# A change to a kernel

A Trainium2 kernel in Tile for eight cores. Each change is traced through the code before it is run; then its result is given, and at the end why.

## The inputs

From the reference program:

~~~python
D_MODEL = 1024
BATCH = 1
SEQ = 512
DEPTH = 1
ATTN_HEAD_DIM = 64
ATTN_Q_HEADS = 16
ATTN_KV_HEADS = 2
ATTN_GROUP = ATTN_Q_HEADS // ATTN_KV_HEADS
ATTN_WIDTH = ATTN_Q_HEADS * ATTN_HEAD_DIM
ATTN_KV_WIDTH = ATTN_KV_HEADS * ATTN_HEAD_DIM
WINDOW = 128
ATTN_BLOCK = 128
HGRN_EXPAND = 128
HGRN_HEADS = D_MODEL // HGRN_EXPAND
HGRN_K = HGRN_EXPAND
HGRN_V = D_MODEL // HGRN_HEADS
HGRN_KEY_WIDTH = HGRN_HEADS * HGRN_K
HGRN_WIDTH = HGRN_HEADS * HGRN_V
CHUNK = 64
FFN_HIDDEN = -(-(8 * D_MODEL) // (3 * 256)) * 256
EPS = 1e-6
NEG_INF = -1e30
IN_SPLITS = (ATTN_WIDTH, ATTN_KV_WIDTH, ATTN_KV_WIDTH,
             HGRN_KEY_WIDTH, HGRN_KEY_WIDTH, HGRN_WIDTH, HGRN_WIDTH,
             D_MODEL, D_MODEL)
IN_WIDTH = sum(IN_SPLITS)
kernel_name = "hybrid_swa_sink_hgrn2_gated_block"
_drawn_inputs = setup_float32
def setup_float32(seed: int = 0) -> dict:
    key = jax.random.key(0)
    ks = jax.random.split(key, 20)
    D, F = D_MODEL, FFN_HIDDEN
    nrm = lambda k, shape, fan_in: jax.random.normal(k, shape, jnp.float32) * fan_in ** -0.5
    gain = lambda k, shape: 1.0 + 0.05 * jax.random.normal(k, shape, jnp.float32)
    return {
        "x": jax.random.normal(ks[0], (BATCH, SEQ, D), jnp.float32),
        "norm_mix_g": gain(ks[1], (DEPTH, D)),
        "w_in": nrm(ks[2], (DEPTH, D, IN_WIDTH), D),
        "b_in": 0.01 * jax.random.normal(ks[3], (DEPTH, IN_WIDTH), jnp.float32),
        "attn_sinks": 0.5 * jax.random.normal(ks[4], (DEPTH, ATTN_Q_HEADS), jnp.float32),
        "hgrn_lb_logits": gain(ks[5], (DEPTH + 1, HGRN_KEY_WIDTH)),
        "hgrn_norm_g": gain(ks[6], (DEPTH, HGRN_WIDTH)),
        "w_branch_attn": nrm(ks[7], (DEPTH, ATTN_WIDTH, D), ATTN_WIDTH),
        "w_branch_hgrn": nrm(ks[8], (DEPTH, HGRN_WIDTH, D), HGRN_WIDTH),
        "w_out": nrm(ks[9], (DEPTH, D, D), D),
        "norm_ffn_g": gain(ks[10], (DEPTH, D)),
        "w_ffn_gate": nrm(ks[11], (DEPTH, D, F), D),
        "w_ffn_up": nrm(ks[12], (DEPTH, D, F), D),
        "w_ffn_down": nrm(ks[13], (DEPTH, F, D), F),
        "norm_final_g": gain(ks[14], (D,)),
    }
def setup_float32(seed=0):
    import zlib
    import numpy as np
    out = dict(_drawn_inputs(seed))
    spreads = {}
    factors = {'b_in': 5.456, 'attn_sinks': 8.0, 'hgrn_lb_logits': 8.0, 'hgrn_norm_g': 3.5}
    for name, (base, spread) in spreads.items():
        noise = np.random.default_rng([zlib.crc32(name.encode()), seed]).standard_normal(out[name].shape)
        drawn = base * np.exp(spread * noise) if base else spread * noise
        out[name] = __import__('jax').numpy.asarray(drawn.astype(out[name].dtype))
    for name, factor in factors.items():
        out[name] = (out[name] * factor).astype(out[name].dtype)
    return out
def setup_inputs():
    return {k: jnp.asarray(v).astype(jnp.bfloat16) for k, v in setup_float32(0).items()}
~~~

## The kernel

This version passes the check below.

~~~python
from concourse import mybir
import concourse.bass as bass
BF = mybir.dt.bfloat16
F32 = mybir.dt.float32
U8 = mybir.dt.uint8
ACTF = mybir.ActivationFunctionType
OP = mybir.AluOpType
AX = mybir.AxisListType
EPS = 1e-6
LNEXP = "natural_log_exp_and_others"
NEG = -1e30
def input_shard_spec():
    ax = ("core_a", "core_b", "hbm")
    return {
        "w_ffn_gate": (None, None, ax),
        "w_ffn_up": (None, None, ax),
        "w_ffn_down": (None, ax, None),
        "hgrn_lb_logits": (None, ax),
        "hgrn_norm_g": (None, ax),
        "attn_sinks": (None, ax),
        "norm_ffn_g": (None, ax),
    }
def kernel(tc, ins, outs):
    nc = tc.nc
    V, S, P, T = nc.vector, nc.scalar, nc.gpsimd, nc.tensor
    G = [list(range(8))]
    ET = mybir.EngineType
    with (
        tc.sbuf_pool(name="sb", bufs=1) as sb,
        tc.sbuf_pool(name="wk", bufs=2) as wk,
        tc.psum_pool(name="psA", bufs=6) as psA,
        tc.psum_pool(name="psB", bufs=2) as psB,
        tc.manual_schedule(engines={ET.Activation, ET.PE, ET.DVE, ET.Pool}),
    ):
        def mm_tile(name, shape=(128, 512)):
            return psA.tile(list(shape), F32, name=name, tag="mm")
        def tp_tile(name):
            return psB.tile([128, 1024], BF, name=name, tag="tp")
        pidg = nc.gpsimd.partition_id()
        xt = [sb.tile([128, 1152], BF, name=f"x{t}", tag=f"x{t}") for t in range(4)]
        xv = ins["x"][0].rearrange("(t p) d -> t p d", p=128)
        for t in range(4):
            nc.sync.dma_start(out=xt[t][:, 0:1024], in_=xv[t])
        pid = nc.sync.partition_id()
        bin_ = ins["b_in"]
        kvo = pidg // 4 * 64
        ident = sb.tile([128, 128], BF, name="ident")
        P.memset(ident[:], 0.0)
        P.affine_select(out=ident[:], in_=ident[:], compare_op=OP.not_equal, fill=1.0, base=0,
                        pattern=[[-1, 128]], channel_multiplier=1)
        rows1 = sb.tile([8, 128], BF, name="rows1")
        rows = sb.tile([11, 128], BF, name="rows")
        rowF = sb.tile([1, 128], BF, name="rowF")
        S.preload_act_table_set(LNEXP)
        S.dma_start(out=rows1[:], in_=ins["norm_mix_g"][0].rearrange("(k p) -> k p", p=128))
        S.dma_start(out=rows[9:11, :], in_=ins["hgrn_lb_logits"][:, :])
        S.dma_start(out=rows[8:9, :], in_=ins["hgrn_norm_g"][:, :])
        b6 = bin_[0, 1280:7424].rearrange("(j c) -> j c", c=1024)
        P.dma_start(out=rows[0:6, :], in_=b6[:, bass.ds(pidg * 128, 128)])
        P.dma_start(out=rows[6:7, :], in_=bin_[:, bass.ds(pidg * 128, 128)])
        P.dma_start(out=rows[7:8, :].rearrange("p (a c) -> p a c", a=2),
                    in_=bin_[:, 1024:1280].rearrange("p (a c) -> p a c", a=2)[:, :, bass.ds(kvo, 64)])
        bv = sb.tile([128, 128], BF, name="bv")
        P.dma_start(out=bv[:], in_=bin_[:, bass.ds(pidg * 128 + 3328, 128)].to_broadcast([128, 128]))
        sinks = sb.tile([128, 2], BF, name="sinks")
        wi = ins["w_in"][0].rearrange("(k p) e -> p k e", p=128)
        def wslice(name, off):
            t = sb.tile([128, 8, 128], BF, name=name, tag=name)
            nc.sync.dma_start(out=t[:], in_=wi[:, :, bass.ds(pid * 128 + off, 128)])
            return t
        def colslice(name, src):
            t = sb.tile([128, 8, 128], BF, name=name)
            nc.sync.dma_start(out=t[:], in_=ins[src][0].rearrange("(k p) e -> p k e", p=128)[:, :, bass.ds(pid * 128, 128)])
            return t
        w_hf = wslice("w_hf", 2304)
        w_hq = wslice("w_hq", 1280)
        nc.sync.dma_start(out=sinks[:], in_=ins["attn_sinks"][:, :].to_broadcast([128, 2]))
        w_v = wslice("w_v", 3328)
        w_aq = wslice("w_aq", 0)
        w_hg = wslice("w_hg", 4352)
        w_kv = sb.tile([128, 8, 2, 128], BF, name="w_kv", tag="w_kv")
        nc.sync.dma_start(out=w_kv[:], in_=wi[:, :, 1024:1280].rearrange("p k (a c) -> p k a c", a=2))
        nc.sync.dma_start(out=rowF[:], in_=ins["norm_ffn_g"][:, :])
        w_gb = wslice("w_gb", 6400)
        w_ga = wslice("w_ga", 5376)
        w_bh = colslice("w_bh", "w_branch_hgrn")
        w_ba = colslice("w_ba", "w_branch_attn")
        xc = sb.tile([128, 4, 128], BF, name="xc")
        nc.sync.dma_start(out=xc[:], in_=ins["x"][0].rearrange("(t p) d -> p t d", p=128)[:, :, bass.ds(pid * 128, 128)])
        w_o = colslice("w_o", "w_out")
        w_g = sb.tile([128, 8, 352], BF, name="w_g")
        w_u = sb.tile([128, 8, 352], BF, name="w_u")
        w_d = sb.tile([128, 3, 1024], BF, name="w_d")
        gfin = sb.tile([128, 256], BF, name="gfin")
        nc.sync.dma_start(out=w_g[:], in_=ins["w_ffn_gate"][0].rearrange("(k p) e -> p k e", p=128))
        nc.sync.dma_start(out=w_u[:], in_=ins["w_ffn_up"][0].rearrange("(k p) e -> p k e", p=128))
        nc.sync.dma_start(out=gfin[:], in_=ins["norm_final_g"][:].rearrange("(j f) -> j f", j=4)
                          .unsqueeze(0).to_broadcast([32, 4, 256]))
        warm = sb.tile([128, 512], BF, name="warm")
        V.memset(warm[:], 0.0)
        eps = sb.tile([128, 1], F32, name="eps")
        V.memset(eps[:], EPS)
        wps = mm_tile("wps")
        for i in range(5):
            T.matmul(wps[:], lhsT=warm[:, 0:128], rhs=warm[:], start=True, stop=True)
        kz = sb.tile([128, 2, 512], BF, name="kz", tag="kz")
        V.memset(kz[:], 0.0)
        ones_m = sb.tile([128, 128], BF, name="ones_m")
        V.memset(ones_m[:], 1.0)
        oneD = sb.tile([128, 128], BF, name="oneD")
        V.memset(oneD[:], 1.0 / 128)
        pidv = nc.vector.partition_id()
        kvg = pidg // 4 * 64
        rmask = sb.tile([128, 8, 64], F32, name="rmask")
        P.memset(rmask[:], 1.0)
        P.memset(rmask[:, :, 0:1], 0.0)
        aT = sb.tile([128, 4, 128], BF, name="aT")
        P.memset(aT[:], 0.0)
        cm = sb.tile([128, 128], BF, name="cm")
        P.memset(cm[:], 1.0)
        P.affine_select(out=cm[:], in_=cm[:], compare_op=OP.is_ge, fill=0.0, base=0,
                        pattern=[[1, 128]], channel_multiplier=-1)
        P.memset(cm[0:64, 64:128], 0.0)
        cmu = sb.tile([128, 4, 128], U8, name="cmu")
        P.tensor_copy(cmu[:], cm[:].unsqueeze(1).to_broadcast([128, 4, 128]))
        amask = sb.tile([128, 2, 256], BF, name="amask")
        P.memset(amask[:], 0.0)
        P.affine_select(out=amask[:], in_=amask[:], compare_op=OP.is_ge, fill=NEG, base=-1,
                        pattern=[[0, 2], [1, 256]], channel_multiplier=-1)
        P.affine_select(out=amask[:], in_=amask[:], compare_op=OP.is_ge, fill=NEG, base=128,
                        pattern=[[0, 2], [-1, 256]], channel_multiplier=1)
        amask0 = sb.tile([128, 2, 160], BF, name="amask0")
        P.memset(amask0[:], NEG)
        P.tensor_copy(amask0[:, :, 32:160], amask[:, :, 128:256])
        pp = {n: sb.tile([128, 2, 256], BF, name=f"pp{n}") for n in range(4)}
        P.memset(pp[0][:, :, 0:96], 0.0)
        g1 = sb.tile([128, 8], F32, name="g1")
        uT = sb.tile([128, 8, 512], BF, name="uT")
        ssq = sb.tile([128, 4], F32, name="ssq")
        rst = sb.tile([128, 4], F32, name="rst")
        dg = sb.tile([128, 4, 128], BF, name="dg")
        rb = sb.tile([128, 512], F32, name="rb")
        rbb = sb.tile([128, 512], BF, name="rbb")
        vec1_ps = mm_tile("vec_ps")
        T.matmul(vec1_ps[:, 0:8], lhsT=rows1[:], rhs=ident[0:8, 0:8], start=True, stop=True)
        tpx = [(psB if q < 2 else psA).tile([128, 2, 512], BF, name="tpx", tag="tp" if q < 2 else "mm")
               for q in range(4)]
        def sq(eng, t):
            j = wk.tile([128, 1024], BF, name="j")
            if eng is S:
                S.activation(j[:], xt[t][:, 0:1024], ACTF.Square, accum_out=ssq[:, t:t + 1])
            else:
                V.scalar_tensor_tensor(j[:], xt[t][:, 0:1024], 1.0, xt[t][:, 0:1024], OP.mult, OP.mult,
                                       accum_out=ssq[:, t:t + 1])
        def xT(t):
            for k in KORD:
                T.transpose(tpx[k // 2][:, k % 2, 128 * t:128 * t + 128], xt[t][:, 128 * k:128 * k + 128], ident[:])
        def evac(k, eng):
            if eng is S:
                S.activation(uT[:, k, :], tpx[k // 2][:, k % 2, :], ACTF.Copy, scale=g1[:, k:k + 1])
            else:
                V.tensor_scalar(uT[:, k, :], tpx[k // 2][:, k % 2, :], g1[:, k:k + 1], None, OP.mult)
        KORD = (2, 3, 0, 1, 6, 7, 4, 5)
        KHF = (2, 3, 0, 1, 6, 7, 4, 5)
        sq(S, 0)
        V.tensor_copy(g1[:], vec1_ps[:, 0:8])
        sq(V, 1)
        sq(S, 2)
        sq(V, 3)
        for t in range(4):
            xT(t)
        vec_ps = mm_tile("vec_ps")
        T.matmul(vec_ps[:, 0:11], lhsT=rows[:], rhs=ident[0:11, 0:11], start=True, stop=True)
        evac(2, S)
        evac(3, S)
        evac(0, V)
        evac(1, V)
        S.activation(rst[:], ssq[:], ACTF.Ln, bias=eps[:], scale=1.0 / 1024)
        S.activation(rst[:], rst[:], ACTF.Exp, scale=-0.5)
        for t in range(4):
            V.tensor_scalar(dg[:, t, :], ident[:], rst[:, t:t + 1], None, OP.mult)
        evac(4, V)
        evac(6, S)
        evac(7, S)
        evac(5, V)
        vec = sb.tile([128, 11], F32, name="vec")
        V.tensor_copy(vec[:], vec_ps[:, 0:11])
        dd = sb.tile([128, 2], F32, name="dd")
        V.tensor_tensor(dd[:, 0:1], vec[:, 9:10], vec[:, 10:11], OP.subtract)
        V.tensor_tensor(dd[:, 1:2], vec[:, 10:11], vec[:, 9:10], OP.subtract)
        p_hf = mm_tile("p_hf")
        rb_ps = mm_tile("rb_ps")
        for i, k in enumerate(KHF):
            T.matmul(p_hf[:], lhsT=w_hf[:, k, :], rhs=uT[:, k, :], start=(i == 0), stop=(i == 7))
            if i == 4:
                for t in range(4):
                    T.matmul(rb_ps[:, 128 * t:128 * t + 128], lhsT=ones_m[:], rhs=dg[:, t, :], start=True, stop=True)
        S.activation(rb[:], rb_ps[:], ACTF.Copy)
        lbs = sb.tile([128, 2], F32, name="lbs")
        S.activation(rbb[:], rb_ps[:], ACTF.Copy)
        S.activation(dd[:], dd[:], ACTF.Exp, scale=-1.0)
        S.activation(dd[:], dd[:], ACTF.Ln, bias=1.0)
        S.activation(lbs[:], dd[:], ACTF.Exp, scale=-1.0)
        lb, omlb = lbs[:, 0:1], lbs[:, 1:2]
        b_hq = vec[:, 0:1]
        b_aq, b_k = vec[:, 6:7], vec[:, 7:8]
        nvec = sb.tile([128, 6], F32, name="nvec")
        V.tensor_scalar(nvec[:], vec[:, 0:6], -1.0, None, OP.mult)
        def sigmoid(out, e, src, neg_bias):
            S.activation(e, src, ACTF.Exp, bias=neg_bias, scale=-1.0)
            S.activation(e, e, ACTF.Ln, bias=1.0)
            S.activation(out, e, ACTF.Exp, scale=-1.0)
        uNt = [sb.tile([128, 1152], BF, name=f"un{q}", tag=f"x{q}") for q in range(4)]
        uN = [uNt[k // 2][:, 512 * (k % 2):512 * (k % 2) + 512] for k in range(8)]
        nomlb = sb.tile([128, 1], F32, name="nomlb")
        t_hf = sb.tile([128, 512], F32, name="t_hf", tag="b")
        V.tensor_tensor(t_hf[:], p_hf[:], rb[:], OP.mult)
        P.tensor_tensor(uN[6], uT[:, 6, :], rbb[:], OP.mult)
        P.tensor_tensor(uN[7], uT[:, 7, :], rbb[:], OP.mult)
        p_hq = mm_tile("p_hq")
        for k in range(8):
            T.matmul(p_hq[:], lhsT=w_hq[:, k, :], rhs=uT[:, k, :], start=(k == 0), stop=(k == 7))
        sig = sb.tile([128, 512], F32, name="sig", tag="sig")
        sigmoid(sig[:], t_hf[:], t_hf[:], nvec[:, 1:2])
        V.tensor_scalar(nomlb[:], omlb, -1.0, None, OP.mult)
        for k in range(4):
            V.tensor_tensor(uN[k], uT[:, k, :], rbb[:], OP.mult)
        logf = sb.tile([128, 512], F32, name="logf", tag="logf")
        S.activation(logf[:], sig[:], ACTF.Ln, bias=lb, scale=omlb)
        kk_ = sb.tile([128, 512], BF, name="kk", tag="kk")
        P.tensor_scalar(kk_[:], sig[:], nomlb[:], omlb, OP.mult, OP.add)
        t_hq = sb.tile([128, 512], F32, name="t_hq", tag="d")
        V.tensor_tensor(t_hq[:], p_hq[:], rb[:], OP.mult)
        sq_ = sb.tile([128, 512], F32, name="sq", tag="sq")
        sigmoid(sq_[:], sq_[:], t_hq[:], nvec[:, 0:1])
        V.tensor_tensor(uN[4], uT[:, 4, :], rbb[:], OP.mult)
        V.tensor_tensor(uN[5], uT[:, 5, :], rbb[:], OP.mult)
        def proj(name, w, ks=range(8), ps=None):
            if ps is None:
                ps = mm_tile(name)
            for k in ks:
                T.matmul(ps[:], lhsT=w(k), rhs=uN[k], start=(k == 0), stop=(k == 7))
            return ps
        p_vh = mm_tile("p_vh")
        for t in range(4):
            for k in range(8):
                T.matmul(p_vh[:, 128 * t:128 * t + 128], lhsT=uT[:, k, 128 * t:128 * t + 128], rhs=w_v[:, k, :],
                         start=(k == 0), stop=(k == 7))
        vh = sb.tile([128, 4, 128], BF, name="vh")
        def vh_cp(t):
            V.scalar_tensor_tensor(vh[:, t, :], p_vh[:, 128 * t:128 * t + 128], rst[:, t:t + 1], bv[:],
                                   OP.mult, OP.add)
        b = sb.tile([128, 512], F32, name="b", tag="b")
        V.tensor_tensor_scan(b[:], rmask[:].rearrange("p a c -> p (a c)"), logf[:], 0.0, OP.mult, OP.add)
        b3 = b[:].rearrange("p (c s) -> p c s", s=64)
        d = sb.tile([128, 8, 64], F32, name="dd_", tag="kz2")
        V.tensor_tensor(d[:], b3, b3[:, :, 31:32].to_broadcast([128, 8, 64]), OP.subtract)
        df = d[:].rearrange("p c s -> p (c s)")
        al = sb.tile([128, 7], F32, name="al")
        V.tensor_tensor(al[:].unsqueeze(2), d[:, 0:7, 63:64], b3[:, 1:8, 31:32], OP.add)
        E1 = sb.tile([128, 512], BF, name="E1", tag="E1")
        E2 = sb.tile([128, 512], BF, name="E2", tag="E2")
        S.activation(E2[:], df, ACTF.Exp, scale=-1.0)
        S.activation(E1[:], df, ACTF.Exp)
        S.activation(al[:], al[:], ACTF.Exp)
        kt = sb.tile([128, 512], BF, name="kt")
        qt = sb.tile([128, 512], BF, name="qt")
        qs = sb.tile([128, 512], BF, name="qs", tag="qs")
        V.scalar_tensor_tensor(qs[:], t_hq[:], b_hq, sq_[:], OP.add, OP.mult)
        V.tensor_tensor(kt[:], kk_[:], E2[:], OP.mult)
        vh_cp(0)
        w_k = sb.tile([128, 8, 2, 64], BF, name="w_k", tag="w_k")
        P.tensor_copy(w_k[:, :, 0, :], w_kv[:, :, 0, bass.ds(kvg, 64)])
        P.tensor_copy(w_k[:, :, 1, :], w_kv[:, :, 1, bass.ds(kvg, 64)])
        for am in (amask, amask0):
            P.tensor_scalar(am[:, :, 0], sinks[:], 8.0, None, OP.mult)
        p_aq = proj("p_aq", lambda k: w_aq[:, k, :])
        wk_ = lambda k: w_k[:, k, :, :].rearrange("p a c -> p (a c)")
        w_hg_ = lambda k: w_hg[:, k, :]
        p_hg = proj("p_hg", w_hg_, range(3))
        kTt = sb.tile([128, 4, 128], BF, name="kTt")
        tp = tp_tile("tpk")
        for p in range(4):
            T.transpose(tp[:, 128 * p:128 * p + 128], kt[:, 128 * p:128 * p + 128], ident[:])
        V.tensor_copy(kTt[:].rearrange("p a c -> p (a c)"), tp[:, 0:512])
        for t in range(1, 4):
            vh_cp(t)
        V.tensor_tensor(qt[:], qs[:], E1[:], OP.mult)
        proj("p_hg", w_hg_, range(3, 8), p_hg)
        qa = sb.tile([128, 512], BF, name="qa")
        S.activation(qa[:], p_aq[:], ACTF.Identity, bias=b_aq)
        va = sb.tile([128, 4, 64], BF, name="va")
        vp = sb.tile([128, 3, 64], BF, name="vp")
        vT = sb.tile([64, 512], BF, name="vT")
        selj = sb.tile([128, 4, 16, 4], BF, name="selj")
        bsum = sb.tile([128, 32, 4], F32, name="bsum")
        idf = sb.tile([128, 16], F32, name="idf")
        i4 = sb.tile([128, 32], F32, name="i4")
        sg = sb.tile([128, 512], BF, name="sg")
        gF = sb.tile([128, 1], F32, name="gF")
        ya_t = sb.tile([128, 512], BF, name="ya_t")
        yh = sb.tile([128, 512], BF, name="yh")
        t1 = sb.tile([128, 512], F32, name="t1", tag="sq")
        sga = sb.tile([128, 512], BF, name="sga")
        sgb = sb.tile([128, 512], BF, name="sgb")
        St = sb.tile([128, 7, 128], BF, name="St")
        Tc = sb.tile([128, 7, 128], F32, name="Tc")
        py, po, U, sc, pT, tpps = {}, {}, {}, {}, {}, {}
        def a_score(n):
            k0 = 32 if n == 0 else 1
            nk = 160 if n == 0 else 256
            pss = mm_tile("pss")
            s_ = pss[:, 0:2 * nk].rearrange("p (h k) -> p h k", h=2)
            am = amask0 if n == 0 else amask
            T.matmul(s_[:, :, 0:k0], lhsT=ident[:], rhs=am[:, :, 0:k0], start=True, stop=True)
            T.matmul(s_[:, :, k0:nk], lhsT=ident[:], rhs=am[:, :, k0:nk], start=True, stop=False)
            T.matmul(s_[:, :, k0:nk], lhsT=qa[:, 128 * n:128 * n + 128],
                     rhs=kz[:, :, 128 * (n + 1) - nk + k0:128 * (n + 1)], start=False, stop=True)
            sc[n] = s_
        def a_exp(n):
            nk = 160 if n == 0 else 256
            mx = wk.tile([128, 2], F32, name="mx", bufs=4)
            V.tensor_reduce(mx[:], sc[n], AX.X, OP.max)
            nm = wk.tile([128, 2], F32, name="nm", bufs=4)
            V.tensor_scalar(nm[:], mx[:], -0.125, None, OP.mult)
            for hd in range(2):
                S.activation(pp[n][:, hd, 256 - nk:256], sc[n][:, hd, :], ACTF.Exp, bias=nm[:, hd:hd + 1], scale=0.125)
        def a_tr(n, eng=None, copy=True):
            tpp = tpps[n] = tp_tile("tpp")
            for hd in range(2):
                for kb in range(2):
                    T.transpose(tpp[:, 256 * hd + 128 * kb:256 * hd + 128 * kb + 128],
                                pp[n][:, hd, 128 * kb:128 * kb + 128], ident[:])
            if copy:
                a_tc(n)
        def a_tc(n):
            pT[n] = wk.tile([128, 2, 2, 128], BF, name="pT", bufs=4)
            V.tensor_copy(pT[n][:].rearrange("p a b c -> p (a b c)"), tpps[n][:, 0:512])
        def a_pv(n):
            h, i0 = n // 2, 128 * (n % 2)
            if n % 2 == 0:
                py[h] = mm_tile("py")
            for c0, blocks in ((0, [(va[:, n, :], 1)] + ([(vp[:, n - 1, :], 0)] if n > 0 else [])),
                               (256, [(ones_m[:, 0:64], 1), (ones_m[:, 0:64], 0)])):
                for i, (w_, kb) in enumerate(blocks):
                    for hd in range(2):
                        T.matmul(py[h][64 * hd:64 * hd + 64, c0 + i0:c0 + i0 + 128], lhsT=w_, rhs=pT[n][:, hd, kb, :],
                                 start=(i == 0), stop=(i == len(blocks) - 1))
        def a_norm(h, f=None, *a):
            rl = wk.tile([128, 256], F32, name="rl")
            S.activation(rl[:], py[h][:, 256:512], ACTF.Ln)
            if f is not None:
                f(*a)
            S.activation(rl[:], rl[:], ACTF.Exp, scale=-1.0)
            V.tensor_tensor(ya_t[:, 256 * h:256 * h + 256], py[h][:, 0:256], rl[:], OP.mult)
        def v_t():
            S.activation(vT[:], p_k[64:128, :], ACTF.Identity, bias=b_k[64:128, :])
            tpv = tp_tile("tpv")
            for t in range(4):
                T.transpose(tpv[:, 64 * t:64 * t + 64], vT[:, 128 * t:128 * t + 128], ident[0:64, 0:64])
            return tpv
        def v_cp(tpv):
            V.tensor_copy(va[:].rearrange("p t c -> p (t c)"), tpv[:, 0:256])
            P.tensor_copy(vp[:], va[:, 0:3])
            P.memset(vp[0:1], 0.0)
        def u_mm():
            U[0], U[1] = mm_tile("U"), mm_tile("U")
            for p in range(4):
                for e in range(2):
                    T.matmul(U[e][:, 128 * p:128 * p + 128], lhsT=kTt[64 * e:64 * e + 64, p, :],
                             rhs=vh[64 * e:64 * e + 64, p, :], start=True, stop=True)
        def state(c):
            uc = U[c % 2][:, 128 * (c // 2):128 * (c // 2) + 128]
            if c == 0:
                V.tensor_copy(Tc[:, 0, :], uc)
            else:
                V.scalar_tensor_tensor(Tc[:, c, :], Tc[:, c - 1, :], al[:, c - 1:c], uc, OP.mult, OP.add)
        def state_s(c):
            if c % 2:
                P.tensor_scalar(St[:, c, :], Tc[:, c, :], al[:, c:c + 1], None, OP.mult)
                return
            S.activation(St[:, c, :], Tc[:, c, :], ACTF.Copy, scale=al[:, c:c + 1])
        osq, lr = {}, {}
        def h_out(h):
            po[h] = mm_tile("po")
            for p in (2 * h, 2 * h + 1):
                o0 = 128 * (p % 2)
                T.matmul(po[h][:, o0:o0 + 128], lhsT=vh[:, p, :], rhs=aT[:, p, :], start=True, stop=False)
                for e in range(2):
                    c = 2 * p + e
                    if c == 0:
                        continue
                    T.matmul(po[h][:, o0 + 64 * e:o0 + 64 * e + 64], lhsT=St[:, c - 1, :],
                             rhs=qt[:, 64 * c:64 * c + 64], start=False, stop=(e == 1))
            osq[h] = wk.tile([128, 256], BF, name="osq")
            S.activation(osq[h][:], po[h][:, 0:256], ACTF.Square)
        pms = {}
        def h_stat1m(h):
            pms[h] = psB.tile([128, 512], F32, name="pm", tag="tp")
            T.matmul(pms[h][:, 0:256], lhsT=oneD[:], rhs=osq[h][:], start=True, stop=True)
        def h_stat1a(h):
            lr[h] = wk.tile([128, 256], F32, name="lr")
            S.activation(lr[h][:], pms[h][:, 0:256], ACTF.Ln, bias=eps[:])
            S.activation(lr[h][:], lr[h][:], ACTF.Exp, scale=-0.5)
        def t1_(h):
            sl = slice(256 * h, 256 * h + 256)
            V.scalar_tensor_tensor(t1[:, sl], po[h][:, 0:256], vec[:, 8:9], lr[h][:], OP.mult, OP.mult)
        def yh_(h):
            sl = slice(256 * h, 256 * h + 256)
            P.tensor_tensor(yh[:, sl], t1[:, sl], sg[:, sl], OP.mult)
        Ya = [sb.tile([128, 8, 256], BF, name=f"Ya{h}") for h in range(2)]
        Yh = [sb.tile([128, 8, 256], BF, name=f"Yh{h}") for h in range(2)]
        Mg = [sb.tile([128, 8, n], BF, name=f"Mg{h}") for h, n in enumerate((128, 128, 128, 128))]
        Hg = [sb.tile([128, 8, n], BF, name=f"Hg{h}") for h, n in enumerate((128, 128, 128, 128))]
        Sg = sb.tile([128, 512], BF, name="Sg")
        Rc = [sb.tile([128, 1024], BF, name=f"Rc{t}") for t in range(3)]
        Rc3 = [sb.tile([128, n], BF, name=f"Rc3{i}") for i, n in enumerate((512, 512))]
        Fo = [sb.tile([128, 8, 256], BF, name=f"Fo{t}") for t in range(2)]
        P.memset(Sg[:], 0.0)
        shared = [y[:] for y in (*Ya, *Yh, *Mg, *Hg, Sg, *Rc, *Rc3, *Fo)]
        with tc.collective(replica_groups=G, shared_outs=shared, sems=22) as cc:
            si = iter(cc.sems)
            def bcast(dst, src, sync=None, **kw):
                s = next(si)
                inc = cc.remote_dma_broadcast_einops(dst, src, remote_sem=s, **kw)
                cc.wait_inc(s, inc, acquire=[dst if sync is None else sync])
            AGP = "R p f -> S p R f"
            w_gb_ = lambda k: w_gb[:, k, :]
            w_ga_ = lambda k: w_ga[:, k, :]
            u_mm()
            ps_a = mm_tile("ps_a")
            for p in range(4):
                T.matmul(ps_a[:, 128 * p:128 * p + 128], lhsT=kt[:, 128 * p:128 * p + 128],
                         rhs=qt[:, 128 * p:128 * p + 128], start=True, stop=True)
            sgf = sb.tile([128, 512], F32, name="sgf", tag="b")
            S.activation(sgf[:], p_hg[:], ACTF.Exp, bias=nvec[:, 3:4], scale=-1.0)
            S.activation(sgf[:], sgf[:], ACTF.Ln, bias=1.0)
            for c in range(3):
                state(c)
                state_s(c)
            S.activation(sg[:], sgf[:], ACTF.Exp, scale=-1.0)
            V.copy_predicated(aT[:].rearrange("p a c -> p (a c)"), cmu[:].rearrange("p a c -> p (a c)"), ps_a[:])
            for c in range(3, 7):
                state(c)
                state_s(c) if c % 2 else None
            p_k = proj("p_k", wk_, range(5))
            h_out(0)
            proj("p_k", wk_, range(5, 8), p_k)
            state_s(4)
            state_s(6)
            V.tensor_scalar(kz[0:64, 0, :], p_k[0:64, :], b_k[0:64, :], None, OP.add)
            V.tensor_copy(kz[64:128, 1, :], kz[0:64, 0, :])
            h_stat1m(0)
            h_stat1a(0)
            p_gb = mm_tile("p_g")
            def gb(lo, hi):
                proj("p_g", w_gb_, range(lo, hi), p_gb)
            gb(0, 2)
            h_out(1)
            gb(2, 3)
            a_score(0)
            a_score(1)
            gb(3, 5)
            tpv = v_t()
            a_score(2)
            a_exp(0)
            a_exp(1)
            h_stat1m(1)
            h_stat1a(1)
            v_cp(tpv)
            t1_(0)
            yh_(0)
            bcast(Yh[0][:], yh[:, 0:256], repeat=AGP)
            a_tr(0, None, False)
            a_score(3)
            gb(5, 7)
            a_tr(1, None, False)
            gb(7, 8)
            a_exp(2)
            a_exp(3)
            a_tc(0)
            a_tc(1)
            gbf = sb.tile([128, 512], F32, name="gbf", tag="logf")
            gaf = sb.tile([128, 512], F32, name="gaf", tag="kz2")
            S.activation(gbf[:], p_gb[:], ACTF.Exp, bias=nvec[:, 5:6], scale=-1.0)
            t1_(1)
            yh_(1)
            bcast(Yh[1][:], yh[:, 256:512], repeat=AGP)
            a_tr(2)
            a_pv(0)
            a_pv(1)
            a_tr(3)
            def gbl():
                S.activation(gbf[:], gbf[:], ACTF.Ln, bias=1.0)
            a_norm(0, gbl)
            bcast(Ya[0][:], ya_t[:, 0:256], repeat=AGP)
            S.activation(sgb[:], gbf[:], ACTF.Exp, scale=-1.0)
            a_pv(2)
            p_ga = mm_tile("p_g")
            def ga(lo, hi):
                proj("p_g", w_ga_, range(lo, hi), p_ga)
            ga(0, 2)
            a_pv(3)
            a_norm(1)
            bcast(Ya[1][:], ya_t[:, 256:512], repeat=AGP)
            ga(2, 8)
            gF_ps = tp_tile("gF_ps")[:, 0:2]
            T.transpose(gF_ps[:, 0:1], rowF[:], ident[0:1, 0:1])
            V.tensor_copy(gF[:], gF_ps[:, 0:1])
            V.tensor_reduce(idf[:], ident[:].rearrange("p (r a) -> p a r", a=16), AX.X, OP.add)
            V.tensor_reduce(i4[:], ident[:].rearrange("p (a j) -> p a j", j=4), AX.X, OP.add)
            V.memset(selj[:], 0.0)
            for j in range(4):
                V.tensor_copy(selj[:, j, :, j:j + 1], idf[:].unsqueeze(2))
            V.tensor_copy(bsum[:], i4[:].unsqueeze(2).to_broadcast([128, 32, 4]))
            sigmoid(sga[:], gaf[:], p_ga[:], nvec[:, 4:5])
            mT = sb.tile([128, 512], BF, name="mT", tag="qs")
            PCS = ((0, 128), (128, 128), (256, 128), (384, 128))
            def keep_warm(n):
                ps = psB.tile([128, 512], F32, name="wps", tag="tp")
                for _ in range(n):
                    T.matmul(ps[:], lhsT=warm[:, 0:128], rhs=warm[:], start=True, stop=True)
            def branch(w, src, o, n):
                pb = mm_tile("pb")
                for r in range(8):
                    T.matmul(pb[:, 0:n], lhsT=w[:, r, :], rhs=src[:, r, o:o + n], start=(r == 0), stop=(r == 7))
                return pb
            tbs = {}
            def merge_b(i):
                lo, n = PCS[i]
                pb = branch(w_bh, Yh[lo // 256], lo % 256, n)
                t_b = tbs[i] = wk.tile([128, 256], F32, name="t_b")
                V.tensor_tensor(t_b[:, 0:n], sgb[:, lo:lo + n], pb[:, 0:n], OP.mult)
            def merge_a(i):
                lo, n = PCS[i]
                sl = slice(lo, lo + n)
                pa = branch(w_ba, Ya[lo // 256], lo % 256, n)
                t_a = wk.tile([128, 256], F32, name="t_a")
                V.tensor_tensor(t_a[:, 0:n], sga[:, sl], pa[:, 0:n], OP.mult)
                V.tensor_tensor(mT[:, sl], t_a[:, 0:n], tbs[i][:, 0:n], OP.add)
                bcast(Mg[i][:], mT[:, sl], repeat=AGP)
            hT = sb.tile([128, 512], BF, name="hT", tag="E1")
            hgT = sb.tile([128, 512], BF, name="hgT", tag="E2")
            rh = sb.tile([128, 512], F32, name="rh", tag="sig")
            hsq = sb.tile([128, 512], BF, name="hsq", tag="kk")
            def h_mm(i):
                lo, n = PCS[i]
                sl = slice(lo, lo + n)
                ph = mm_tile("ph")
                for a in range(n // 128):
                    T.matmul(ph[:, 128 * a:128 * a + 128], lhsT=xc[:, lo // 128 + a, :], rhs=ident[:],
                             start=(a == 0), stop=False, skip_group_check=True)
                for r in range(8):
                    T.matmul(ph[:, 0:n], lhsT=w_o[:, r, :], rhs=Mg[i][:, r, :], start=False, stop=(r == 7),
                             skip_group_check=True)
                V.tensor_scalar(hgT[:, sl], ph[:, 0:n], gF[:], None, OP.mult)
                bcast(Hg[i][:], hgT[:, sl], repeat=AGP)
                S.activation(hsq[:, sl], ph[:, 0:n], ACTF.Square)
                S.activation(hT[:, sl], ph[:, 0:n], ACTF.Copy)
            def h_stat():
                pst = psB.tile([128, 512], F32, name="pst", tag="tp")
                T.matmul(pst[:], lhsT=ones_m[:], rhs=hsq[:], start=True, stop=True)
                srow = sb.tile([1, 512], BF, name="srow")
                V.tensor_copy(srow[:, 0:256], pst[0:1, 0:256])
                V.tensor_copy(srow[:, 256:512], pst[0:1, 256:512])
                bcast(Sg[0:8, :], srow[:], repeat="R p f -> S (R p) f", sync=Sg[:])
            zT = sb.tile([128, 3, 512], BF, name="zT", tag="w_kv")
            MS = (128, 128, 96)
            def ffn_mm(i, m):
                n = PCS[i][1]
                pgu = mm_tile("pgu")
                for e, w in enumerate((w_g, w_u)):
                    for r in range(8):
                        T.matmul(pgu[0:MS[m], n * e:n * e + n], lhsT=w[:, r, 128 * m:128 * m + MS[m]], rhs=Hg[i][:, r, :],
                                 start=(r == 0), stop=(r == 7))
                return pgu
            def rstd_h():
                pr_ = psB.tile([128, 512], F32, name="pr", tag="tp")
                T.matmul(pr_[:], lhsT=ones_m[:], rhs=Sg[:], start=True, stop=True)
                S.activation(rh[:], pr_[:], ACTF.Ln, bias=eps[:], scale=1.0 / 1024)
                S.activation(rh[:], rh[:], ACTF.Exp, scale=-0.5)
            ab_tags = iter(("d", "logf", "b", "kz", "w_k", "kz2") * 2)
            def ffn_scale(i, m, pgu):
                lo, n = PCS[i]
                pm_ = MS[m]
                tag = next(ab_tags)
                ab = sb.tile([128, 2, 256], F32, name="ab", tag=tag)
                V.tensor_tensor(ab[0:pm_, :, 0:n], pgu[0:pm_, 0:2 * n].rearrange("p (e c) -> p e c", e=2),
                                rh[0:pm_, lo:lo + n].unsqueeze(1).to_broadcast([pm_, 2, n]), OP.mult)
                return ab
            def ffn_act(i, m, ab):
                lo, n = PCS[i]
                pm_ = MS[m]
                s1_ = wk.tile([128, 256], BF, name="s1_", bufs=3)
                S.activation(s1_[0:pm_, 0:n], ab[0:pm_, 0, 0:n], ACTF.Silu)
                V.tensor_tensor(zT[0:pm_, m, lo:lo + n], s1_[0:pm_, 0:n], ab[0:pm_, 1, 0:n], OP.mult)
            pays = [sb.tile([128, 1152], BF, name="pay", tag=f"x{t}")[:, 0:1024] for t in range(4)]
            def pay_zero():
                for t in range(4):
                    V.memset(pays[t], 0.0)
            def hxt(h):
                tph = tp_tile("tph")
                for i in range(2):
                    T.transpose(tph[:, 128 * i:128 * i + 128], hT[:, 256 * h + 128 * i:256 * h + 128 * i + 128], ident[:])
                for i in range(2):
                    V.tensor_copy(pays[2 * h + i][:, bass.ds(pidv * 128, 128)], tph[:, 128 * i:128 * i + 128])
            A2A = "R (S a) f -> S (R a) f"
            def down(t, i):
                pay = pays[t]
                ps = mm_tile("pd")
                for m in range(3):
                    T.matmul(ps[:], lhsT=zT[0:MS[m], m, 128 * t:128 * t + 128],
                             rhs=w_d[0:MS[m], m, 512 * i:512 * i + 512], start=(m == 0), stop=(m == 2))
                dst = pay[:, 512 * i:512 * i + 512]
                V.tensor_tensor(dst, ps[:], dst, OP.add)
                if t == 3:
                    bcast(Rc3[i][:], dst, rearrange=A2A)
                elif i == 1:
                    bcast(Rc[t][:], pay, rearrange=A2A)
            outv = outs[0][0].rearrange("(t r a) (j f) -> t (a j) r f", t=4, r=8, j=4)
            accs, fss, fos = {}, {}, {}
            def f_acc(ts, js=(0, 1, 2, 3)):
                if js[0] == 0:
                    accs[ts] = mm_tile("acc")
                for j in js:
                    for i, t in enumerate(ts):
                        src = Rc[t][:, 256 * j:256 * j + 256] if t < 3 else Rc3[j // 2][:, 256 * (j % 2):256 * (j % 2) + 256]
                        T.matmul(accs[ts][64 * i:64 * i + 64, 0:256], lhsT=selj[:, j].rearrange("p a j -> p (a j)"),
                                 rhs=src, start=(j == 0), stop=(j == 3))
            def f_sq(ts):
                n = 64 * len(ts)
                fj = wk.tile([128, 256], BF, name="fj")
                fs = fss[ts] = wk.tile([128, 1], F32, name="fs", bufs=4)
                S.activation(fj[0:n], accs[ts][0:n, 0:256], ACTF.Square, accum_out=fs[0:n])
            def f_out(ts):
                n = 64 * len(ts)
                acc, fs = accs[ts], fss[ts]
                ptot = psB.tile([128, 512], F32, name="ptot", tag="tp")
                T.matmul(ptot[0:n, 0:1], lhsT=bsum[0:n].rearrange("p a c -> p (a c)")[:, 0:n], rhs=fs[0:n],
                         start=True, stop=True)
                fr = wk.tile([128, 1], F32, name="fr")
                S.activation(fr[0:n], ptot[0:n, 0:1], ACTF.Ln, bias=eps[0:n, :], scale=1.0 / 1024)
                S.activation(fr[0:n], fr[0:n], ACTF.Exp, scale=-0.5)
                fo = wk.tile([128, 256], BF, name="fo", bufs=3)
                V.scalar_tensor_tensor(fo[0:n], acc[0:n, 0:256], fr[0:n], gfin[0:n], OP.mult, OP.mult)
                fos[ts] = fo
            def f_send(ts, t):
                F, p0 = Fo[t // 2], 64 * (t % 2)
                q0 = 64 * ts.index(t)
                bcast(F[p0:p0 + 64], fos[ts][q0:q0 + 64], repeat=AGP)
                nc.sync.dma_start(out=outv[t], in_=F[p0:p0 + 64])
            for i in (0, 2):
                merge_b(i)
                merge_b(i + 1)
                merge_a(i)
                merge_a(i + 1)
            for i in range(4):
                h_mm(i)
            pgu, abt = {}, {}
            pgu[0, 0] = ffn_mm(0, 0)
            h_stat()
            pay_zero()
            pgu[0, 1] = ffn_mm(0, 1)
            pgu[0, 2] = ffn_mm(0, 2)
            rstd_h()
            S.dma_start(out=w_d[:, 0:2, :], in_=ins["w_ffn_down"][0][0:256, :].rearrange("(m p) d -> p m d", p=128))
            S.dma_start(out=w_d[0:96, 2, :], in_=ins["w_ffn_down"][0][256:352, :])
            for m in range(3):
                abt[0, m] = ffn_scale(0, m, pgu[0, m])
            for m in range(3):
                pgu[1, m] = ffn_mm(1, m)
                abt[1, m] = ffn_scale(1, m, pgu[1, m])
            S.preload_act_table(ACTF.Silu)
            hxt(0)
            hxt(1)
            def gu(i, m):
                pgu[i, m] = ffn_mm(i, m)
            def sc_(i, m):
                abt[i, m] = ffn_scale(i, m, pgu[i, m])
            def act(*ms):
                for i, m in ms:
                    ffn_act(i, m, abt[i, m])
            gu(2, 0)
            act((0, 0), (0, 1), (0, 2))
            sc_(2, 0)
            gu(2, 1)
            act((1, 0), (1, 1))
            sc_(2, 1)
            gu(2, 2)
            act((1, 2), (2, 0))
            sc_(2, 2)
            down(0, 0)
            act((2, 1), (2, 2))
            down(0, 1)
            gu(3, 0)
            sc_(3, 0)
            act((3, 0),)
            down(1, 0)
            down(1, 1)
            gu(3, 1)
            sc_(3, 1)
            act((3, 1),)
            gu(3, 2)
            sc_(3, 2)
            act((3, 2),)
            S.preload_act_table_set(LNEXP)
            down(2, 0)
            f_acc((0, 1))
            f_sq((0, 1))
            down(2, 1)
            down(3, 0)
            f_out((0, 1))
            f_send((0, 1), 0)
            down(3, 1)
            f_send((0, 1), 1)
            f_acc((2,))
            f_sq((2,))
            f_out((2,))
            f_send((2,), 2)
            f_acc((3,), (0, 1))
            f_acc((3,), (2, 3))
            f_sq((3,))
            f_out((3,))
            f_send((3,), 3)
~~~

## The check

Each version is built for the chip and then run in the instruction-level simulator with its race detector on. The run must end, and the outputs must be finite and agree with the reference within bounds. A version can fail by a data race, a semaphore race, a deadlock, NaN or inf, wrong values, a read of memory that it has not written, or a refusal by the build. The simulator fills memory that was never written with NaN and refuses most reads of bytes that still belong to an earlier tile. Tile gives a tile its slot at its first write; tiles of one tag take their slots in the order in which the code first writes them, while other ready work may be reordered; a deadlock over slots is found when the kernel is built.

## Change 1, to the kernel above

~~~diff
--- before.py
+++ after.py
@@ -40,7 +40,7 @@
         xt = [sb.tile([128, 1152], BF, name=f"x{t}", tag=f"x{t}") for t in range(4)]
         xv = ins["x"][0].rearrange("(t p) d -> t p d", p=128)
         for t in range(4):
-            nc.sync.dma_start(out=xt[t][:, 0:1024], in_=xv[t])
+            (nc.sync if t % 2 == 0 else nc.scalar).dma_start(out=xt[t][:, 0:1024], in_=xv[t])
         pid = nc.sync.partition_id()
         bin_ = ins["b_in"]
         kvo = pidg // 4 * 64
@@ -142,7 +142,6 @@
         rb = sb.tile([128, 512], F32, name="rb")
         rbb = sb.tile([128, 512], BF, name="rbb")
         vec1_ps = mm_tile("vec_ps")
-        T.matmul(vec1_ps[:, 0:8], lhsT=rows1[:], rhs=ident[0:8, 0:8], start=True, stop=True)
         tpx = [(psB if q < 2 else psA).tile([128, 2, 512], BF, name="tpx", tag="tp" if q < 2 else "mm")
                for q in range(4)]
         def sq(eng, t):
@@ -163,12 +162,15 @@
         KORD = (2, 3, 0, 1, 6, 7, 4, 5)
         KHF = (2, 3, 0, 1, 6, 7, 4, 5)
         sq(S, 0)
-        V.tensor_copy(g1[:], vec1_ps[:, 0:8])
         sq(V, 1)
         sq(S, 2)
+        V.tensor_copy(g1[:], vec1_ps[:, 0:8])
         sq(V, 3)
-        for t in range(4):
-            xT(t)
+        xT(0)
+        xT(1)
+        T.matmul(vec1_ps[:, 0:8], lhsT=rows1[:], rhs=ident[0:8, 0:8], start=True, stop=True)
+        xT(2)
+        xT(3)
         vec_ps = mm_tile("vec_ps")
         T.matmul(vec_ps[:, 0:11], lhsT=rows[:], rhs=ident[0:11, 0:11], start=True, stop=True)
         evac(2, S)
@@ -178,7 +180,7 @@
         S.activation(rst[:], ssq[:], ACTF.Ln, bias=eps[:], scale=1.0 / 1024)
         S.activation(rst[:], rst[:], ACTF.Exp, scale=-0.5)
         for t in range(4):
-            V.tensor_scalar(dg[:, t, :], ident[:], rst[:, t:t + 1], None, OP.mult)
+            (V if t < 3 else P).tensor_scalar(dg[:, t, :], ident[:], rst[:, t:t + 1], None, OP.mult)
         evac(4, V)
         evac(6, S)
         evac(7, S)
@@ -192,7 +194,7 @@
         rb_ps = mm_tile("rb_ps")
         for i, k in enumerate(KHF):
             T.matmul(p_hf[:], lhsT=w_hf[:, k, :], rhs=uT[:, k, :], start=(i == 0), stop=(i == 7))
-            if i == 4:
+            if i == 5:
                 for t in range(4):
                     T.matmul(rb_ps[:, 128 * t:128 * t + 128], lhsT=ones_m[:], rhs=dg[:, t, :], start=True, stop=True)
         S.activation(rb[:], rb_ps[:], ACTF.Copy)
@@ -497,13 +499,15 @@
             S.activation(sgb[:], gbf[:], ACTF.Exp, scale=-1.0)
             a_pv(2)
             p_ga = mm_tile("p_g")
-            def ga(lo, hi):
-                proj("p_g", w_ga_, range(lo, hi), p_ga)
-            ga(0, 2)
+            def ga(h, lo, hi):
+                for k in range(lo, hi):
+                    T.matmul(p_ga[:, 256 * h:256 * h + 256], lhsT=w_ga[:, k, :], rhs=uN[k][:, 256 * h:256 * h + 256],
+                             start=(k == 0), stop=(k == 7))
+            ga(0, 0, 4)
             a_pv(3)
             a_norm(1)
             bcast(Ya[1][:], ya_t[:, 256:512], repeat=AGP)
-            ga(2, 8)
+            ga(0, 4, 8)
             gF_ps = tp_tile("gF_ps")[:, 0:2]
             T.transpose(gF_ps[:, 0:1], rowF[:], ident[0:1, 0:1])
             V.tensor_copy(gF[:], gF_ps[:, 0:1])
@@ -513,7 +517,11 @@
             for j in range(4):
                 V.tensor_copy(selj[:, j, :, j:j + 1], idf[:].unsqueeze(2))
             V.tensor_copy(bsum[:], i4[:].unsqueeze(2).to_broadcast([128, 32, 4]))
-            sigmoid(sga[:], gaf[:], p_ga[:], nvec[:, 4:5])
+            for h in range(2):
+                sl = slice(256 * h, 256 * h + 256)
+                if h:
+                    ga(1, 0, 8)
+                sigmoid(sga[:, sl], gaf[:, sl], p_ga[:, sl], nvec[:, 4:5])
             mT = sb.tile([128, 512], BF, name="mT", tag="qs")
             PCS = ((0, 128), (128, 128), (256, 128), (384, 128))
             def keep_warm(n):
@@ -591,9 +599,16 @@
             def ffn_act(i, m, ab):
                 lo, n = PCS[i]
                 pm_ = MS[m]
-                s1_ = wk.tile([128, 256], BF, name="s1_", bufs=3)
-                S.activation(s1_[0:pm_, 0:n], ab[0:pm_, 0, 0:n], ACTF.Silu)
-                V.tensor_tensor(zT[0:pm_, m, lo:lo + n], s1_[0:pm_, 0:n], ab[0:pm_, 1, 0:n], OP.mult)
+                z = zT[0:pm_, m, lo:lo + n]
+                if i < 3:
+                    s1_ = wk.tile([128, 256], BF, name="s1_", bufs=3)
+                    S.activation(s1_[0:pm_, 0:n], ab[0:pm_, 0, 0:n], ACTF.Silu)
+                    V.tensor_tensor(z, s1_[0:pm_, 0:n], ab[0:pm_, 1, 0:n], OP.mult)
+                    return
+                s2_ = wk.tile([128, 2, 128], F32, name="s2_", bufs=2)
+                sigmoid(s2_[0:pm_, 0, :], s2_[0:pm_, 0, :], ab[0:pm_, 0, 0:n], 0.0)
+                V.tensor_tensor(s2_[0:pm_, 1, :], ab[0:pm_, 0, 0:n], ab[0:pm_, 1, 0:n], OP.mult)
+                V.tensor_tensor(z, s2_[0:pm_, 0, :], s2_[0:pm_, 1, :], OP.mult)
             pays = [sb.tile([128, 1152], BF, name="pay", tag=f"x{t}")[:, 0:1024] for t in range(4)]
             def pay_zero():
                 for t in range(4):
@@ -605,16 +620,18 @@
                 for i in range(2):
                     V.tensor_copy(pays[2 * h + i][:, bass.ds(pidv * 128, 128)], tph[:, 128 * i:128 * i + 128])
             A2A = "R (S a) f -> S (R a) f"
-            def down(t, i):
+            def down(t, i, split=1):
                 pay = pays[t]
                 ps = mm_tile("pd")
-                for m in range(3):
-                    T.matmul(ps[:], lhsT=zT[0:MS[m], m, 128 * t:128 * t + 128],
-                             rhs=w_d[0:MS[m], m, 512 * i:512 * i + 512], start=(m == 0), stop=(m == 2))
-                dst = pay[:, 512 * i:512 * i + 512]
-                V.tensor_tensor(dst, ps[:], dst, OP.add)
+                n = 512 // split
+                for c in range(split):
+                    for m in range(3):
+                        T.matmul(ps[:, n * c:n * c + n], lhsT=zT[0:MS[m], m, 128 * t:128 * t + 128],
+                                 rhs=w_d[0:MS[m], m, 512 * i + n * c:512 * i + n * c + n], start=(m == 0), stop=(m == 2))
+                    dst = pay[:, 512 * i + n * c:512 * i + n * c + n]
+                    V.tensor_tensor(dst, ps[:, n * c:n * c + n], dst, OP.add)
                 if t == 3:
-                    bcast(Rc3[i][:], dst, rearrange=A2A)
+                    bcast(Rc3[i][:], pay[:, 512 * i:512 * i + 512], rearrange=A2A)
                 elif i == 1:
                     bcast(Rc[t][:], pay, rearrange=A2A)
             outv = outs[0][0].rearrange("(t r a) (j f) -> t (a j) r f", t=4, r=8, j=4)
@@ -649,11 +666,9 @@
                 q0 = 64 * ts.index(t)
                 bcast(F[p0:p0 + 64], fos[ts][q0:q0 + 64], repeat=AGP)
                 nc.sync.dma_start(out=outv[t], in_=F[p0:p0 + 64])
-            for i in (0, 2):
+            for i in range(4):
                 merge_b(i)
-                merge_b(i + 1)
                 merge_a(i)
-                merge_a(i + 1)
             for i in range(4):
                 h_mm(i)
             pgu, abt = {}, {}
@@ -691,11 +706,12 @@
             sc_(2, 2)
             down(0, 0)
             act((2, 1), (2, 2))
+            S.preload_act_table_set(LNEXP)
             down(0, 1)
             gu(3, 0)
             sc_(3, 0)
+            down(1, 0)
             act((3, 0),)
-            down(1, 0)
             down(1, 1)
             gu(3, 1)
             sc_(3, 1)
@@ -703,16 +719,15 @@
             gu(3, 2)
             sc_(3, 2)
             act((3, 2),)
-            S.preload_act_table_set(LNEXP)
             down(2, 0)
             f_acc((0, 1))
             f_sq((0, 1))
             down(2, 1)
-            down(3, 0)
             f_out((0, 1))
             f_send((0, 1), 0)
-            down(3, 1)
             f_send((0, 1), 1)
+            down(3, 0)
+            down(3, 1, 2)
             f_acc((2,))
             f_sq((2,))
             f_out((2,))
~~~

### Trace

1. The hunks in order.
- `xt` loads: t=1 and t=3 move to the scalar queue. They fill tags x1 and x3.
- The `vec1_ps` matmul leaves its place before `tpx`. The copy to `g1` moves below `sq(S, 2)`. The matmul reappears between `xT(1)` and `xT(2)`. PSUM tag "mm" and `g1` are touched.
- `dg[:, 3, :]` is made by gpsimd.
- The `rb_ps` matmuls move from i == 4 to i == 5.
- `ga` is split in two 256-column halves of `p_ga`, with `sigmoid` per half.
- `ffn_act` for i == 3 uses a new F32 tile `s2_` (2 x 128 columns, 2 bufs) and `sigmoid`.
- `down` gains `split`; `Rc3[i]` is sent from `pay`.
- The merge order becomes b, a per piece.
- The LNEXP preload moves earlier, and `act((3, 0),)` goes after `down(1, 0)`.
- `down(3, 0)` and `down(3, 1, 2)` go after both `f_send((0, 1), ...)`.

2. `xt` on two queues. The readers of `xt[1]` are `sq(V, 1)` and `xT(1)`, and both name the tile, so they depend on that DMA whichever queue issues it. Scalar DMAs are legal for a plain copy, and the kernel already issues others there. No shape changes. The tags x0..x3 are next written by `uNt`, after the transposes and squares have read them. This closes on the tile dependencies.

3. The `vec1_ps` move. The new order, line by line, from the tile call on:
 - `vec1_ps = mm_tile("vec_ps")`, which only names a tile.
 - `sq(S, 0)`, `sq(V, 1)`, `sq(S, 2)`, none of which touches it.
 - `V.tensor_copy(g1[:], vec1_ps[:, 0:8])`, a read.
 - `sq(V, 3)`, `xT(0)`, `xT(1)`.
 - `T.matmul(vec1_ps[:, 0:8], lhsT=rows1[:], ...)`, the first and only write.
 Is there any earlier writer of these eight columns under this name? The only other matmul into an "mm" tile before is `wps`, a different tile. The removed line was the only write ahead of the copy. In the passing version that matmul stood before `tpx` and the copy followed it.

4. Can the scheduler put the matmul ahead of the copy? Dependencies are gathered from accesses in the order the code makes them, so a read that comes before a write gives a write-after-read edge: the matmul must follow the copy. Moreover `tc.manual_schedule` lists DVE and PE, so each keeps its code order. Nothing makes the vector engine wait for the tensor engine here. The copy has no producer at all.

5. What the copy then meets. A tile gets its slot at its first write. At the copy, `vec1_ps` has had none, so the read either falls on a tile without a slot or on a bank that nothing has written for this tile. Up to here the tag has had one first write, `wps`; its bank holds zeros from `warm`, and it belongs to another tile. A fresh bank would be NaN. Either way the eight columns read are not data of `vec1_ps`. Even were the read let through, `g1` would never get the `norm_mix_g` values, and `evac(2, S)` uses `g1[:, 2:3]` as its scale. The suspicion is followed to a failure: a read of memory not written.

6. Slots of tag "mm" otherwise. First writes in the new order are `wps`, `tpx[2]` (k=6 in `xT(0)`), `tpx[3]` (k=4), `vec1_ps`, `vec_ps`, `p_hf`, `rb_ps`. The seventh takes the slot of `wps`, which has no readers. Nothing cycles, apart from the reader without a writer in step 5.

7. `dg[:, 3, :]` on gpsimd: `ident` and `rst` lie in SBUF and the output is SBUF, so the rule that GpSimd cannot touch PSUM is respected. The `rb_ps` matmul for t=3 waits on it by the tile dependency. The shift to i == 5 only changes PE order; `p_hf` and `rb_ps` are separate tiles, so the start flag of one does not touch the other's bank.

8. `ga` halves. `ga(0, 0, 4)` and `ga(0, 4, 8)` complete columns 0:256 with start at k=0 and stop at k=7. `ga(1, 0, 8)` starts on columns 256:512 of the same bank. Does its start flag damage half 0? The Trainium skill's PSUM page says that the flag clears the written bits of the whole bank but not the data, and half 0 no longer accumulates. `a_pv(3)` in between writes `py`, another bank. The sigmoid of half 0 reads `p_ga` on ScalarE before `ga(1, 0, 8)` is issued in code; same-bank accesses of two engines are serialised. `gaf` and `sga` slices are disjoint. Closed.

9. `ffn_act` at i=3: `PCS[3]` has n=128, which equals the last dimension of `s2_`. `sigmoid` writes `s2_[.., 0, :]` with Exp of `-ab`, then Ln with bias 1.0, then Exp. The first write precedes the in-place reads, and the bias 0.0 is an immediate like the 1.0 used before. The gate inputs are of order a few units, so Exp stays finite. The product reads slot 1 after it is written. The LNEXP preload comes after `act((2, 1), (2, 2))`, the last Silu, so the set matches.

10. `down` with split=2: n=256, c=0 and 1 cover 512 columns of `ps` and of `pay`. The second start clears bits only, and the vector add of c=0 reads finished data, ordered by bank. `Rc3[1]` is sent from `pay[:, 512:1024]` after both adds. `f_acc((2,))` still follows `down(2, 1)`, and `f_acc((3,), ...)` follows both `down(3, ...)`. `zT` of token block 3 is complete by `act((3, 2),)` before `down(3, 0)`. `down(1, 0)` needs columns 128:256 only, which come from i=1.

11. Merge order b, a: `t_b` for piece i is read in `merge_a(i)` at once, with two buffers. `bcast` calls stay in the same sequence of `Mg`, and the count of sends does not change: 4 + 4 + 4 + 1 + 3 + 2 + 4 = 22, equal to `sems=22`.

12. Weighing. The one fault is the copy of `vec1_ps` into `g1` ahead of its only writer. It holds on every schedule and is met near the start. The likeliest report is a read of unwritten memory; a refusal by the build for a tile read before it has a slot, or a stall, are lesser alternatives, and NaN or wrong values would come only if the read were let through.

Verdict before the run: it reads memory that it has not written, or goes out of bounds (chance of passing: 3 in 100).

### Result

The version read memory that it had not written, or went out of bounds.

~~~text
concourse.bass_interp.WorkerFailure: Worker process crashed during simulation: 1 (exit code 1), 2 (exit code 1), 3 (exit code 1), 4 (exit code 1), 5 (exit code 1), 6 (exit code 1), 7 (exit code 1), 8 (exit code 1)
Worker 1 raised RuntimeError: Attempt to read data for psum tensor vec_ps_223 (id: 2) accessed memory that's uninitialized
(The other workers' errors are in this exception's `raised`, and on stderr.)
~~~

## Trying a fix

Steps 3 to 5 found it: the message's psum tensor `vec_ps_223` is `vec1_ps`, named "vec_ps", read by the `g1` copy before its only matmul. The write must precede the read in code; moving the copy and `sq(V, 3)` below the matmul keeps both engines' changed orders.

~~~diff
--- before.py
+++ after.py
@@ -165,9 +165,9 @@
         sq(V, 1)
         sq(S, 2)
-        V.tensor_copy(g1[:], vec1_ps[:, 0:8])
-        sq(V, 3)
         xT(0)
         xT(1)
         T.matmul(vec1_ps[:, 0:8], lhsT=rows1[:], rhs=ident[0:8, 0:8], start=True, stop=True)
+        V.tensor_copy(g1[:], vec1_ps[:, 0:8])
+        sq(V, 3)
         xT(2)
         xT(3)
~~~

The copy now depends on the matmul, which needs only `rows1`, `ident` and the queue ahead of it, so no cycle arises. DVE still runs `sq(V, 1)`, copy, `sq(V, 3)`. The four `j` tiles and the "mm" tiles keep their first-write order. The remaining risk is a fault in the later hunks that this one hid, chiefly the `p_ga` halves, `s2_` or the reordered sends; their dependencies close on reading, so passing is likely. Chance of passing: 88 in 100.

The patched version passed the check.

The run confirms the order of matmul and copy in the simulator; the patched version was not run on a chip. The patch cures the fault and adds no more order than the read needs. It gives up no engine order of change 1. Moving the copy alone would also give it its producer, but `sq(V, 3)` would then run ahead of it on DVE. The other hunks passed together, and no run tested one alone.

## Why change 1 failed

The rule, from the code's order: a tile must be written, in code order, before it is read, since a read traced first gets no producer and the later write is ordered behind it. Before the change the matmul ahead of `tpx` protected the copy.

A chip would be harmed: by the Trainium skill's PSUM page PSUM data persists within a process and reads 0.0 in a fresh one's first kernel, so `g1` would scale `uT` wrongly.

The trace in hindsight. The forecast before the first run was right, and steps 3 to 5 decided it.

Step 6 is false in "`tpx[2]` (k=6 in `xT(0)`), `tpx[3]` (k=4)". The index is `k // 2`, so k=6 writes `tpx[3]` and k=4 writes `tpx[2]`; by `KORD`, `tpx[3]` is first written before `tpx[2]`. The count is not affected: `rb_ps` is still the seventh first write of the tag.

Recounted and right: 22 sends in step 11. Step 9's size of the gate inputs was a guess. The first result settles the doubt left in steps 5 and 12: the build accepted the read and the simulator refused it. The patched version's pass with the other hunks unchanged settles them, taken together, for the simulator.

To carry over. When a producer is moved later in a Tile kernel, check that in code order it still stands before every read that needs the bytes it writes, since a read traced first gets no wait for it and the write is ordered behind the read.
